# A change to a kernel

A Trainium2 kernel in Tile. Each change is traced through the code before it is run; then its result is given, and at the end why.

## The inputs

From the reference program:

~~~python
D_MODEL = 1024
BATCH = 1
SEQ = 256
DEPTH = 2
DEC_BATCH = 1
DEC_SEQ = 1024
PAST_LEN = 512
GRID_W = 64
N_REC = (DEPTH + 1) // 2
N_ATT = DEPTH // 2
POOL_WIDTH = D_MODEL // 2
POOL_WINDOWS = (2, 4, 8, 16)
POOL_GROUPS = len(POOL_WINDOWS)
POOL_GROUP_DIM = POOL_WIDTH // POOL_GROUPS
REC_WIDTH = D_MODEL // 2
REC_HEAD_DIM = 128
REC_HEADS = REC_WIDTH // REC_HEAD_DIM
CHUNK = 16
REC_IN_WIDTH = 2 * POOL_WIDTH + 5 * REC_WIDTH
REC_OUT_IN = POOL_WIDTH + REC_WIDTH
ATT_HEAD_DIM = 128
ATT_HEADS = D_MODEL // ATT_HEAD_DIM
ATT_KV_HEADS = 2
ATT_WIDTH = ATT_HEADS * ATT_HEAD_DIM
KV_WIDTH = ATT_KV_HEADS * ATT_HEAD_DIM
ATT_IN_WIDTH = 2 * ATT_WIDTH + 2 * KV_WIDTH
AXIS_DIM = ATT_HEAD_DIM // 2
Q_BLOCK = 128
ROPE_THETA = 10000.0
EPS = 1e-6
F_MIN = 1e-6
kernel_name = "hybrid_pool_hgrn2_gqa_prefix_diffusion_step"
_drawn_inputs = setup_inputs
def setup_inputs(seed: int = 0) -> dict:
    key = jax.random.key(seed)
    ks = jax.random.split(key, 21)
    f32 = jnp.float32
    def nrm(k, shape, scale):
        return jax.random.normal(k, shape, f32) * scale
    D = D_MODEL
    return {
        "x_prompt": nrm(ks[0], (BATCH, SEQ, D), 1.0),
        "x_sample": nrm(ks[1], (DEC_BATCH, DEC_SEQ, D), 1.0),
        "c": nrm(ks[2], (DEC_BATCH, D), 1.0),
        "state_hgrn": nrm(ks[3], (DEC_BATCH, N_REC, 2, REC_HEADS, REC_HEAD_DIM, REC_HEAD_DIM), 0.5),
        "cache_k": nrm(ks[4], (DEC_BATCH, N_ATT, PAST_LEN, ATT_KV_HEADS, ATT_HEAD_DIM), 1.0),
        "cache_v": nrm(ks[5], (DEC_BATCH, N_ATT, PAST_LEN, ATT_KV_HEADS, ATT_HEAD_DIM), 1.0),
        "c_ctx": nrm(ks[6], (D,), 1.0),
        "ada_w": nrm(ks[7], (DEPTH, D, 3 * D), 0.5 * D ** -0.5),
        "ada_b": nrm(ks[8], (DEPTH, 3 * D), 0.02),
        "norm_pre": 1.0 + nrm(ks[9], (DEPTH, D), 0.05),
        "norm_post": 1.0 + nrm(ks[10], (DEPTH, D), 0.05),
        "rec_w_in": nrm(ks[11], (N_REC, D, REC_IN_WIDTH), D ** -0.5),
        "rec_lb_logits": nrm(ks[12], (N_REC, 2, REC_WIDTH), 0.1),
        "rec_head_norm": 1.0 + nrm(ks[13], (N_REC, REC_HEAD_DIM), 0.05),
        "pool_w": nrm(ks[14], (N_REC, POOL_GROUPS, POOL_GROUP_DIM, POOL_GROUP_DIM), POOL_GROUP_DIM ** -0.5),
        "pool_scale": 1.0 + nrm(ks[15], (N_REC, POOL_WIDTH), 0.05),
        "rec_w_out": nrm(ks[16], (N_REC, REC_OUT_IN, D), REC_OUT_IN ** -0.5),
        "att_w_in": nrm(ks[17], (N_ATT, D, ATT_IN_WIDTH), D ** -0.5),
        "att_q_norm": 1.0 + nrm(ks[18], (N_ATT, ATT_HEAD_DIM), 0.05),
        "att_k_norm": 1.0 + nrm(ks[19], (N_ATT, ATT_HEAD_DIM), 0.05),
        "att_w_out": nrm(ks[20], (N_ATT, ATT_WIDTH, D), ATT_WIDTH ** -0.5),
    }
def setup_inputs(seed=0):
    import zlib
    import numpy as np
    out = dict(_drawn_inputs(seed))
    spreads = {}
    factors = {'state_hgrn': 8.0,
     'norm_post': 2.858,
     'rec_head_norm': 4.735,
     'pool_scale': 5.469,
     'att_q_norm': 8.0}
    for name, (base, spread) in spreads.items():
        noise = np.random.default_rng([zlib.crc32(name.encode()), seed]).standard_normal(out[name].shape)
        drawn = base * np.exp(spread * noise) if base else spread * noise
        out[name] = __import__('jax').numpy.asarray(drawn.astype(out[name].dtype))
    for name, factor in factors.items():
        out[name] = (out[name] * factor).astype(out[name].dtype)
    return out
~~~

## The kernel

This version passes the check below. Parts that the changes do not touch are left out, as marked.

~~~python
from contextlib import ExitStack
import concourse.bass as bass
import concourse.tile as tile
from concourse import mybir
from concourse._compat import with_exitstack
F32 = mybir.dt.float32
F32R = mybir.dt.float32r
I32 = mybir.dt.int32
U8 = mybir.dt.uint8
AF = mybir.ActivationFunctionType
ALU = mybir.AluOpType
AX = mybir.AxisListType
PSUM = bass.MemoryType.PSUM
DRAM = bass.MemoryType.DRAM
P = 128
D = 1024
KC = D // P
LAT = 1024
CTX = 256
TILES = ((0, 512), (512, 512), (1024, 256))
EPS = 1e-6
F_MIN = 1e-6
WINDOWS = (2, 4, 8, 16)
HEADS = 4
LEVELS = (1, 2, 4, 8, 16, 32, 64)
QHEADS = 8
HD = 128
PAST = 512
SCALE = HD ** -0.5
WPRI = 3000
# ... lines 31 to 42 stand in the diff
G_ORDER = (((0,), range(8)), ((2,), range(4)), ((2, 1), range(4, 8)), ((1,), range(4)))
MID_PB = 5
MID_P0 = 5
MID_A2 = 6
MID_PRI = 300
FPRI2 = 2000
POST_US = 3.2
POST_PC = (5.0, 5.0, 2.0)
# ... lines 51 to 58 stand in the diff
LOAD_AHEAD = 6
GATE_STEP = 2.6
GATE_US = 8.0
WIN_US = 14.0
SPLIT_AHEAD = 3
RSQRT_SEED = float(0x5F3759DF)
@with_exitstack
def kernel_body(
    ctx: ExitStack,
    tc: tile.TileContext,
    xT, cT, ada, ada_b, npre, npost, w0, lb, hnorm, pool_w, pool_s, w0o,
    w1q, w1g, w1o, qn, kn, ck, cv, st, ident_d, masks_d, rope_c, rope_s, edge_d,
    yT, nst, nk, nv,
):
# ... lines 73 to 75 left out
    cp = ctx.enter_context(tc.tile_pool(name="cp", bufs=1))
    dp = ctx.enter_context(tc.tile_pool(name="dp", bufs=1, space=DRAM))
    def const(name, src, shape):
        t = cp.tile(shape, F32, tag=name, name=name)
        dma(t, src)
# ... lines 81 to 87 left out
    def later(name, src, shape):
        t = cp.tile(shape, F32, tag=name, name=name)
        late_consts.append((t, src))
# ... lines 91 to 123 left out
    cat_d = [
        [[dp.tile([P, n], F32, tag=f"cat{l}_{k}_{i}", name=f"cat{l}_{k}_{i}") for i, (_, n) in enumerate(TILES)]
         for k in range(KC)] for l in range(2)
    ]
    x1_d = [[dp.tile([P, n], F32, tag=f"x1_{k}_{i}", name=f"x1_{k}_{i}") for i, (_, n) in enumerate(TILES)] for k in range(KC)]
    g_d = [[dp.tile([P, n], F32, tag=f"g_{k}_{i}", name=f"g_{k}_{i}") for i, (_, n) in enumerate(TILES)] for k in range(KC)]
    q_d = [[dp.tile([P, n], F32, tag=f"q_{k}_{i}", name=f"q_{k}_{i}") for i, (_, n) in enumerate(TILES)] for k in range(KC)]
    small = ctx.enter_context(tc.tile_pool(name="small", bufs=3))
    def rsqrt_cols(src, n, scale):
        v = small.tile([P, 16], F32, tag="rs_v", name="rs_v")[:, :n]
        V.tensor_scalar(v, src, scale, EPS, op0=ALU.mult, op1=ALU.add)
# ... lines 135 to 137 left out
        for _ in range(3):
# ... lines 139 to 149 left out
    def row_bcast(cols, nch, ps_bc, bc_tag):
        pb = ps_bc.tile([P, 512], F32, tag=bc_tag, name="pb")
        for c in range(nch):
            T.transpose(pb[:, c * P : (c + 1) * P], cols[:, c : c + 1].to_broadcast([P, P]), ident)
        return pb
# ... lines 155 to 219 left out
    def prenorm_apply(l, i, xs, pb, hh, hl, tp, ks=range(KC)):
        n = TILES[i][1]
        s = seq_of(i)
        for k in ks:
            t = tp.tile([P, 512], F32, tag="ht", name="ht")[:, :n]
            V.scalar_tensor_tensor(t, xs[k], a_pre[l][:, k, s : s + 1], pb[:, :n], op0=ALU.mult, op1=ALU.mult)
            A.activation(hh[k], t, AF.Identity, bias=mod[l][:, k, s : s + 1])
            V.scalar_tensor_tensor(hl[k], t, mod[l][:, k, s : s + 1], hh[k].bitcast(F32), op0=ALU.add, op1=ALU.subtract)
    def alloc_h(pool, l, lazy=False):
        def high_slot(i, k, dtype=F32R):
            return pool.tile([P, TILES[i][1]], dtype, tag=f"hh{i}_{k}", name=f"hh{l}_{i}_{k}")
        hh = [[None if lazy else high_slot(i, k) for k in range(KC)] for i in range(len(TILES))]
        hl = [[None] * KC for _ in TILES]
        def low_slot(i, k, dtype):
            return pool.tile([P, TILES[i][1]], dtype, tag=f"hl{i}_{k}", name=f"hl{l}_{i}_{k}")
        return hh, hl, low_slot, high_slot
    wp = ctx.enter_context(tc.tile_pool(name="wp", bufs=1))
    def raw_w(src, name="w_raw"):
        raw = wp.tile([P, 512], F32, tag="wr", name=name, bufs=3)
        dma(raw, src)
# ... lines 240 to 250 left out
    hp0_cm = tc.tile_pool(name="hp0", bufs=1)
    hp0 = hp0_cm.__enter__()
    hh, hl, low0, _ = alloc_h(hp0, 0)
    class Issue:
# ... lines 255 to 260 left out
        def spawn(self, prio, gen, delay=0.0):
            self.tasks.append([self.clock + delay, prio, gen])
        def run(self):
            while self.tasks or self.fills:
                best = None
                for t in self.tasks:
                    ok = t[0]() if callable(t[0]) else t[0] <= self.clock
                    if ok and (best is None or t[1] < best[1]):
                        best = t
                if best is not None:
                    r = next(best[2], None)
                    if r is None:
# ... lines 273 to 277 left out
                while self.fills and r == "end":
# ... lines 279 to 281 left out
                if r == "end" or r == "blocked":
# ... lines 283 to 287 left out
    def mm(out, lhsT, rhs, start, stop):
        T.matmul(out, lhsT, rhs, start=start, stop=stop)
        n = 1
        for x in out.shape[1:]:
            n *= x
        iss.spend(max(n, 256) / 2370.0 if lhsT.dtype == F32R else max(n, 128) / 600.0)
    def transpose(out, src):
        T.transpose(out, src, ident)
        iss.spend(0.11)
    def load_half(w, src, half, pri=WPRI, **kw):
        with tc.high_priority(offset=pri):
            raw = raw_w(src[:, half * 512 : (half + 1) * 512])
            hi, lo = split_w(raw, **kw)
        w[0].extend(hi[:, k * P : (k + 1) * P] for k in range(4))
        w[1].extend(lo[:, k * P : (k + 1) * P] for k in range(4))
    def load_w(src, pri=WPRI, **kw):
        w = [], []
# ... lines 305 to 313 stand in the diff
            mm(ps, w[1][k], rh[k], False, k == KC - 1)
            if k < KC - 1:
                yield 0
        done(ps)
        yield 0
    def chunk_fills(chunks, load, first=None):
        w = first[0] if first else load(chunks[0][0])
        for j, (src, cond, tiles) in enumerate(chunks):
            while not cond():
                yield "blocked"
            nxt = load(chunks[j + 1][0]) if j + 1 < len(chunks) else None
            for make in tiles:
                yield from make(w)
            w = nxt
    iss = Issue()
    ch, cl = [[[None] * KC for _ in TILES] for _ in range(2)]
    def cat_split(i, k, raw, lo_eng):
        n = TILES[i][1]
        ch[i][k] = hp0.tile([P, n], F32R, tag=f"hh{i}_{k}", name=f"ch{i}_{k}")
        cl[i][k] = hp0.tile([P, n], F32R, tag=f"hl{i}_{k}", name=f"cl{i}_{k}")
        A.copy(ch[i][k], raw)
        lo_eng.tensor_tensor(cl[i][k], raw, ch[i][k].bitcast(F32), op=ALU.subtract)
    cat_raw, w_mid = [], []
# ... lines 337 to 345 stand in the diff
        masks = rp.tile([P, 7, P], U8, tag="masks", name="masks")
        ORDER = (1, 0, 2)
        seen = set()
        def has(*keys):
            return lambda: all(k in seen for k in keys)
        def r1(tag, i):
            return rp.tile([P, TILES[i][1]], F32, tag=f"{tag}_{i}", name=f"{tag}_{i}")
        def r2(tag, i):
            return rp.tile([P, 2, TILES[i][1]], F32, tag=f"{tag}_{i}", name=f"{tag}_{i}")
        def silu_evac(ps, out):
            A.activation(out, ps, AF.Sigmoid)
            V.tensor_tensor(out, ps, out, op=ALU.mult)
        def halves(ap, h):
            v = ap.rearrange("p (b two h) -> p b two h", two=2, h=h)
            return v[:, :, 0, :], v[:, :, 1, :]
        def cut(t, off, ln, lev):
            x = t[:, 0, off : off + ln]
            gap = t.ap[1][0]
            return bass.AP(x.tensor, x.offset, [list(x.ap[0]), [2 * lev, ln // (2 * lev)], [lev + gap, 2], [1, lev]])
        Q, F, VT, GT, GP, U, GOT = {}, {}, {}, {}, {}, {}, {}
# ... lines 366 to 372 stand in the diff
                G.tensor_scalar(k2[:, d, :], f[:, d, :], -1.0, 1.0, op0=ALU.mult, op1=ALU.add)
# ... lines 374 to 379 stand in the diff
            yield KD_US if h else KD0_US
            pl = lv.tile([P, 512], F32, tag="lv", name="lv_d")[:, :n]
            for c in range(nch):
                s = slice(c * P, (c + 1) * P)
                mm(pl[:, s], kd[:, s], q[:, s], True, True)
            A.copy(am, pl)
            tt, off = f, 0
            def kcopy(lev):
                kc = r1("KC", i)
# ... lines 389 to 395 stand in the diff
                    s = slice(c * P, (c + 1) * P)
                    mm(pl[:, s].rearrange("p (b two h) -> p b two h", two=2, h=lev), kc[:, s],
                       cut(q2, c * P, P, lev), True, True)
                nb = n // (2 * lev)
                gap = tt.ap[1][0]
                x = cut(k2, 0, n, lev)
                t0 = tt[:, 0, 1:2]
                tk = bass.AP(t0.tensor, t0.offset, [list(t0.ap[0]), [2, nb], [gap - 1, 2], [0, lev]])
                V.tensor_tensor(x, x, tk, op=ALU.mult)
                if lev < 64:
                    kc = kcopy(2 * lev)
                shp = [P, nb, lev]
                x = halves(q2[:, 1, :], lev)[1]
                V.tensor_tensor(x, x, halves(tt[:, 0, :], 1)[0].to_broadcast(shp), op=ALU.mult)
# ... lines 410 to 431 left out
            seen.add(("got", h, i))
        def vtrans(h, i):
# ... lines 434 to 436 left out
            pt = ms.tile([P, 512], F32, tag="ms", name="vtp")[:, :n]
# ... lines 438 to 440 left out
            seen.add(("v", h, i))
        def s_tile(tag):
            return rp.tile([P, P], F32, tag=tag, name=tag, bufs=6 if tag == "SF" else 9)
        def step(s_prev, a_col, u, tag):
            s_new = s_tile(tag)
            with tc.high_priority(offset=FPRI):
                if s_prev is None:
# ... lines 448 to 451 left out
        def out(h, i, sf, sb):
            n = TILES[i][1]
            nch = n // P
            _, q2, am, _ = GOT[h, i]
            yield has(("g", h, i))
            yield lambda: len([x for x in seen if x[0] == "sq"]) < 2
            v, g = VT[i], GT[i]
            seen.add(("sq", h, i))
            po = ms.tile([P, 512], F32, tag="ms", name="po")[:, :n]
            for c in range(nch):
                s = slice(c * P, (c + 1) * P)
                ops = [(v[:, s], am[:, s])]
                if sf[c] is not None:
                    ops.append((sf[c], q2[:, 1, s]))
                if sb[c] is not None:
# ... lines 467 to 473 left out
            seen.add(("out", h, i))
# ... lines 475 to 478 left out
            seen.discard(("sq", h, i))
# ... lines 480 to 482 left out
            pb = ms.tile([P, 512], F32, tag="ms", name="pb")[:, :n]
            for c in range(nch):
                transpose(pb[:, c * P : (c + 1) * P], y[:, c : c + 1].to_broadcast([P, P]))
            with tc.high_priority(offset=FPRI):
                V.tensor_tensor(g, g, pb, op=ALU.mult)
            dma(cat_d[0][4 + h][i], g)
            seen.add(("g_used", h, i))
        def finish(h):
            sf = [None] * 10
            sb = [None] * 10
            if h:
                yield has(*[("out", h - 1, i) for i in range(3)])
# ... lines 495 to 498 left out
            def update(i, d):
# ... lines 500 to 502 left out
                pt = ms.tile([P, 512], F32, tag="ms", name="kt_p")[:, :n]
# ... lines 504 to 510 left out
                pu = ms.tile([P, 512], F32, tag="ms", name="u_p")[:, :n]
# ... lines 512 to 527 left out
            yield has(("got", h, 1), ("v", h, 1))
            yield FIN_US
            back(1, (yield from update(1, 1)))
            uf1 = rp.tile([P, 512], F32, tag="UF", name="UF")
            A.copy(uf1, (yield from update(1, 0)))
            yield has(("got", h, 0), ("v", h, 0))
            back(0, (yield from update(0, 1)))
            fwd(0, (yield from update(0, 0)))
            yield 1.0
            iss.spawn(1, out(h, 0, sf[0:4], sb[0:4]))
            yield has(("out", h, 0))
            fwd(1, uf1)
            yield 1.0
            iss.spawn(1, out(h, 1, sf[4:8], sb[4:8]))
            yield has(("got", h, 2), ("v", h, 2))
            tot = GOT[h, 2][3]
            uf = yield from update(2, 0)
            sf[9] = step(None, None, uf[:, 0:P], "SF")
            fin_f = step(sf[9], tot[:, 0, 1:2], uf[:, P : 2 * P], "SF")
            ub = yield from update(2, 1)
# ... lines 548 to 552 left out
            iss.spawn(1, out(h, 2, [None, sf[9]], [sb[8], None]))
# ... lines 554 to 557 left out
        def pool_tail(g):
            w = WINDOWS[g]
            hw = w // 2
            yield has(*[("u", g, i) for i in range(3)])
            u = U[0]
            E_ = G if g else V
            for i in (0, 1, 2):
                n = TILES[i][1]
                src, st_, tog = u[:, pos[i] - hw : pos[i] + n + hw - 1], 1, 0
                span = n + w - 1
                while st_ < w:
                    span -= st_
                    b = rp.tile([P, 528], F32, tag=f"pb{tog}", name=f"pb{tog}")[:, :span]
                    E_.tensor_tensor(b, src[:, :span], src[:, st_ : st_ + span], op=ALU.add)
                    src, st_, tog = b, st_ * 2, 1 - tog
                if i != 1:
                    E_.tensor_tensor(src[:, 0:hw], src[:, 0:hw], edge[:, g, 0:hw], op=ALU.mult)
                if i != 0 and hw > 1:
                    e = src[:, n - hw + 1 : n]
# ... lines 577 to 579 left out
                d = rp.tile([P, 528], F32, tag=f"pb{tog}", name="pd")[:, :n]
                V.scalar_tensor_tensor(
                    d, src[:, :n], 1.0 / w, u[:, pos[i] : pos[i] + n], op0=ALU.mult, op1=ALU.subtract)
                if i == 2:
                    seen.add(("u_used", g))
                yield PT_US
                yield has(("gp", g, i))
                pp = ms.tile([P, 512], F32, tag="ms", name="pp")[:, :n]
# ... lines 588 to 593 left out
                seen.add(("gp_used", g, i))
        MENG = V
        AENG = {mybir.EngineType.PE}
        def modulations():
            for l, jb in ((0, 4), (0, 5), (1, 2), (1, 0), (1, 3), (1, 1)):
                acc = [rp.tile([P, 512], F32, tag=f"macc{s}", name=f"macc{s}") for s in range(2)]
                for k in range(KC):
                    raw = ada_tile(l, jb, k, rp, "ada", 2)
                    for s in range(2):
                        if k == 0:
                            MENG.tensor_scalar(acc[s], raw, sil_c[:, k, s : s + 1], None, op0=ALU.mult)
                        else:
                            MENG.scalar_tensor_tensor(
                                acc[s], raw, sil_c[:, k, s : s + 1], acc[s], op0=ALU.mult, op1=ALU.add)
                    yield MOD_US
                pm = sm.tile([P, 16], F32, tag="sm", name="pm")[:, :8].rearrange("p (j s) -> p j s", s=2)
                for j in range(4):
                    for s in range(2):
                        mm(pm[:, j, s : s + 1], acc[s][:, j * P : (j + 1) * P], one_c, True, True)
                mod_bias(l, jb, pm)
                yield 0.0
# ... lines 615 to 629 stand in the diff
                    F[i] = r2("F", i)
                f = F[i][:, d, :]
                A.activation(f, ps, AF.Sigmoid)
# ... lines 633 to 647 stand in the diff
                silu_evac(ps, GT[i])
                seen.add(("g", h, i))
            cond = has(*[("g_used", h - 1, i) for i in range(3)]) if h else has(*[("h", i) for i in tiles])
            return w0[24 + h], cond, [pf(24 + h, i, lambda ps, i=i: done(i, ps)) for i in tiles]
        GROUPS = (3, 2, 1, 0)
        def c_u(g, tiles=(0, 1, 2)):
            def done(i, ps):
                if U.get("g") != g:
                    U["g"] = g
                    U[0] = rp.tile([P, UW], F32, tag="pu", name="pu")
                    for lo, hi in ((0, 8), (LOFF + LAT, COFF), (COFF + CTX, UW)):
                        G.memset(U[0][:, lo:hi], 0.0)
                A.copy(U[0][:, pos[i] : pos[i] + TILES[i][1]], ps)
                seen.add(("u", g, i))
            cond = has(("u_used", g + 1)) if g < 3 else has(*[("h", i) for i in tiles])
            return w0[g], cond, [pf(g, i, lambda ps, i=i: done(i, ps)) for i in tiles]
        def c_gp(g, tiles=(0, 1, 2)):
            def done(i, ps):
                GP[i] = r1("GP", i)
                silu_evac(ps, GP[i])
                seen.add(("gp", g, i))
                if g == 0 and i == 0:
                    raws = [t[:, j, :] for t in [r2(tag, 0) for tag in ("K2", "Q2", "F")] for j in range(2)]
                    raws += [r1(tag, 0) for tag in ("A", "V")]
                    for k in range(1, KC):
                        dma(raws[k], cat_d[0][k][0])
                        cat_split(0, k, raws[k], G)
                    cat_raw.append(raws[0])
# ... lines 676 to 682 stand in the diff
            (("Q", 0), ("KC", 0), ("KC", 1), ("pu", 2), ("F", 1), ("UF", 1)),
        )
        def ada_load(jb, half):
            raws = []
            for tag, i in SLOT_TAGS[half]:
                if tag in ("K2", "Q2", "F"):
                    t = r2(tag, i)
                    raws += [t[:, 0, :], t[:, 1, :]]
                elif tag in ("pu", "UF"):
                    t = rp.tile([P, i * 512], F32, tag=tag, name=tag)
                    raws += [t[:, x * 512 : (x + 1) * 512] for x in range(i)]
                else:
                    raws.append(r1(tag, i))
            for k in range(KC):
# ... lines 697 to 721 left out
        def x_rows(i, y):
            n = TILES[i][1]
            pb = ms.tile([P, 512], F32, tag="ms", name="pb")[:, :n]
            for c in range(n // P):
                transpose(pb[:, c * P : (c + 1) * P], y[:, c : c + 1].to_broadcast([P, P]))
            return pb
        def x_apply(i, pb, ks):
            n = TILES[i][1]
            s = seq_of(i)
            def low(k, t):
                hl[i][k] = low0(i, k, F32R)
                V.scalar_tensor_tensor(
                    hl[i][k], t, mod[0][:, k, s : s + 1], hh[i][k].bitcast(F32), op0=ALU.add, op1=ALU.subtract)
            held = None
            for k in ks:
                t = rp.tile([P, 512], F32, tag="kt", name="ht", bufs=2)[:, :n]
                V.scalar_tensor_tensor(t, x_of(i, k), a_pre[0][:, k, s : s + 1], pb, op0=ALU.mult, op1=ALU.mult)
                A.activation(hh[i][k], t, AF.Identity, bias=mod[0][:, k, s : s + 1])
                if held:
                    low(*held)
                held = (k, t)
            low(*held)
# ... lines 744 to 747 left out
                mm(pr[g : g + 32], sil_w[:, k, :], raws[k], k < 4, k >= 4)
                yield pause
            row = r1("GP", 0)
            A.copy(row, pr)
            yield 1.0
            pm = sm.tile([P, 16], F32, tag="sm", name="pm")[:, :8].rearrange("p (j s) -> p j s", s=2)
            for j in range(4):
                mm(pm[:, j, :], row[:, j * P : (j + 1) * P], pick, True, True)
            mod_bias(0, jb, pm)
        def small_loads():
            dma(pw_t, pool_w)
            dma(edge, edge_d)
            for t, src in late_consts:
                dma(t, src)
# ... lines 762 to 768 stand in the diff
            r2_ = ada_load(2, 0)
            x_load(1)
            r0_ = ada_load(0, 1)
            acc = rp.tile([P, 512], F32, tag="macc0", name="xacc")
            x_squares(1, acc, V)
            yield from mod_rows(2, r2_, 0.0)
            mod_pre(0, 0)
            lower_bounds()
            for j in range(3):
                load_part(j, 0)
            r3_ = ada_load(3, 0)
            r1_ = ada_load(1, 2)
            load_part(0, 1)
            load_part(1, 1)
# ... lines 783 to 785 left out
            for _ in range(XC_STEP):
                yield next(rows)
            y = x_cols(1, acc)
            yield from rows
            pb = x_rows(1, y)
            x_apply(1, pb, range(4))
            yield from mod_rows(3, r3_, 0.0)
            mod_pre(0, 1)
            seen.add("h1a")
            small_loads()
            yield 1.0
            yield from mod_rows(1, r1_, 0.0)
            x_apply(1, pb, range(4, 8))
            acc0 = rp.tile([P, 512], F32, tag="macc1", name="xacc")
            x_squares(0, acc0, V)
            yield 2.0
            seen.add(("h", 1))
            yield X0_WAIT
            y = x_cols(0, acc0)
# ... lines 805 to 817 stand in the diff
            while "h1a" not in seen:
                yield "blocked"
            gens = [make(w) for make, w, _ in parts]
            for j in range(3):
                for _ in range(4):
                    next(gens[j])
                    yield 0
                if j == 0:
                    load_part(2, 1)
            while ("h", 1) not in seen:
                yield "blocked"
            for j in range(3):
                yield from gens[j]
                if j == 0:
                    first.append(load_w(c_v(0)[0], act_hi=True))
        rest = (0, 2)
        chunks = [c(x, (1,)) for c, x in ((c_v, 0), (c_g, 0), (c_u, 3), (c_gp, 3))]
        chunks += [c_q(0, rest), c_f(0, 0, rest), c_f(0, 1, rest), c_v(0, rest)]
        for h in range(HEADS):
            g = 3 - h
            if h:
                chunks += [c_q(h), c_f(h, 0), c_f(h, 1), c_v(h)]
            ts = (0, 1, 2) if h else rest
            chunks += [c_u(g, ts), c_gp(g, ts), c_g(h, ts)] if h < 3 else [c_g(h), c_u(g), c_gp(g)]
            for j, i in enumerate(ORDER):
                iss.spawn(3 + j, levels(h, i))
# ... lines 844 to 850 stand in the diff
    AENG = {mybir.EngineType.PE, mybir.EngineType.DVE}
    with ExitStack() as es, tc.manual_schedule(engines=AENG):
        phase_a(es)
    hp_cm = tc.tile_pool(name="hp1", bufs=1, side="right", reuse_waits="tile")
    hp = hp_cm.__enter__()
    hh1, hl1, low1, high1 = alloc_h(hp, 1, lazy=True)
    MIDENG = {mybir.EngineType.PE}
    def mid_phase(es):
        ent = es.enter_context
        rp = ent(tc.tile_pool(name="rm", bufs=1, reuse_waits="tile"))
        pj = ent(tc.tile_pool(name="m_pj", bufs=4, space=PSUM, reuse_waits="tile"))
        bc = ent(tc.tile_pool(name="m_bc", bufs=2, space=PSUM, reuse_waits="tile"))
        sm = ent(tc.tile_pool(name="m_sm", bufs=1, space=PSUM, reuse_waits="tile"))
        seen = set()
        def has(*keys):
            return lambda: all(k in seen for k in keys)
# ... lines 867 to 877 left out
        def out_done(o, i, ps):
# ... lines 879 to 888 left out
            if o == KC - 1:
                iss.spawn(1 + i, post_chain(i))
        def stats(src, n):
            nch = n // P
            pc = sm.tile([P, 16], F32, tag="sm", name="pc")[:, :nch]
            for c in range(nch):
                mm(pc[:, c : c + 1], src[:, c * P : (c + 1) * P], inv_d, True, True)
# ... lines 896 to 898 left out
            pb = bc.tile([P, 512], F32, tag="bc", name="pb")[:, :n]
            for c in range(nch):
                transpose(pb[:, c * P : (c + 1) * P], y[:, c : c + 1].to_broadcast([P, P]))
            return pb
        def post_chain(i):
# ... lines 904 to 906 left out
            pb = yield from stats(acc[i], n)
            a2 = ring("acc", n, 3)
            for k in range(KC):
# ... lines 910 to 912 left out
                V.scalar_tensor_tensor(y, y, g_post[0][:, k, s : s + 1], pb, op0=ALU.mult, op1=ALU.mult)
# ... lines 914 to 922 left out
            pb = yield from stats(a2, n)
            for k in range(KC):
                y = y_of(i, k)
                t = ring("ht", n, 2)
                V.scalar_tensor_tensor(t, y, a_pre[1][:, k, s : s + 1], pb, op0=ALU.mult, op1=ALU.mult)
# ... lines 928 to 933 left out
            seen.add(("h", i))
# ... lines 935 to 940 left out
        def po(o, i):
            return lambda w: proj_fill(pj, f"po_{i}_{o}", i, w, ch[i], cl[i], lambda ps: out_done(o, i, ps))
        def pg(o, i):
            return lambda w: proj_fill(pj, f"pg_{i}_{o}", i, w, hh1[i], hl1[i], lambda ps: g_done(o, i, ps))
# ... lines 945 to 947 left out
        for tiles, os in OUT_ORDER:
            chunks += [(w0o[o], has(), [po(o, i) for i in tiles]) for o in os]
        for tiles, os in G_ORDER:
            cond = has(*[("h", i) for i in tiles])
            chunks += [(w1g[o], cond, [pg(o, i) for i in tiles]) for o in os]
        iss.fills.append(chunk_fills(chunks, lambda src: load_w(src, act_hi=True), w_mid))
        iss.run()
# ... lines 955 to 957 left out
    kvp = tc.tile_pool(name="kv", bufs=1, reuse_waits="tile")
# ... lines 959 to 971 left out
    def load_block(col):
        whs, wls = [], []
        for kk in range(KC // 2):
            with tc.high_priority(offset=WPRI):
                raw = raw_w(w1q[col, :, kk * 512 : (kk + 1) * 512])
# ... lines 977 to 980 left out
    def tok_steps(ps, i, c, w, ks=range(KC)):
        s = slice(c * P, (c + 1) * P)
        for k in ks:
# ... lines 984 to 994 left out
    def phase_b(es):
        ent = es.enter_context
        rp = ent(tc.tile_pool(name="rb", bufs=2, reuse_waits="tile"))
        pj = ent(tc.tile_pool(name="b_pj", bufs=5, space=PSUM, reuse_waits="tile"))
        tr = ent(tc.tile_pool(name="b_tr", bufs=3, space=PSUM, reuse_waits="tile"))
        seen = set()
        def has(*keys):
            return lambda: all(k in seen for k in keys)
# ... lines 1003 to 1011 left out
        def t256(tag, bufs=2):
# ... lines 1013 to 1082 left out
        def block(b):
            def make(i):
                def gen(w):
                    nch = TILES[i][1] // P
                    zs = []
                    ss = small.tile([P, 8], F32, tag="ss", name="ss")[:, : 2 * nch]
                    new = lambda c: pj.tile([P, 512], F32, tag="pj", name=f"tok_{b}_{i}_{c}")[:, :256]
                    begun = [new(c) for c in range(nch)] if i == 1 else []
                    for ks in (range(4), range(4, 6)) if begun else ():
                        for c in range(nch):
                            yield from tok_steps(begun[c], i, c, w, ks)
                    for c in range(nch):
                        ps = begun[c] if begun else new(c)
                        yield from tok_steps(ps, i, c, w, range(6 if begun else 0, KC))
                        z = t256("zr", 8)
                        A.copy(z, ps)
                        sq = t256("sq", 3)
                        A.activation(sq, ps, AF.Square)
                        V.tensor_reduce(
                            ss[:, 2 * c : 2 * c + 2], sq.rearrange("p (h d) -> p h d", d=HD), axis=AX.X, op=ALU.add)
                        zs.append(z)
                        yield 0
                    iss.spawn(b, normed(b, i, zs, ss))
                return gen
            return b, has(), [make(i) for i in (2, 0, 1)]
        def vgen(i, c):
            def gen(w):
                ps = pj.tile([P, 512], F32, tag="pj", name=f"v_{i}_{c}")[:, :256]
                yield from tok_steps(ps, i, c, w)
# ... lines 1112 to 1115 left out
        iss.spawn(9, cache(), 10.0)
        chunks = [block(b) for b in range(5)] + [(5, has(), [vgen(i, c) for i, c in vwork[:VSPLIT]])]
        iss.fills.append(chunk_fills(chunks, load_block))
        iss.run()
# ... lines 1120 to 1123 left out
    def phase_c(es):
        ent = es.enter_context
        rp = ent(tc.tile_pool(name="rc", bufs=2, reuse_waits="tile"))
        ss = ent(tc.tile_pool(name="c_s", bufs=4, space=PSUM, reuse_waits="tile"))
        pt_p = ent(tc.tile_pool(name="c_pt", bufs=2, space=PSUM, reuse_waits="tile"))
        po_p = ent(tc.tile_pool(name="c_po", bufs=2, space=PSUM, reuse_waits="tile"))
# ... lines 1130 to 1155 left out
        def unit_setup(hd, parts):
            rows = parts[-1][4] + 1
            u = dict(hd=hd, parts=parts, rows=rows, sps=[])
# ... lines 1159 to 1161 left out
        def score_part(u, x):
            hd = u["hd"]
            qc, gi, ko, kn_, row = u["parts"][x]
# ... lines 1165 to 1175 left out
        def expo_bias(u):
            u["nm"] = u["mx"]
            if u["rows"] == 1:
                u["nm"] = small.tile([P, 1], F32, tag="nm", name="nm")
                V.tensor_reduce(u["nm"], u["mx"][:, : len(u["parts"])], axis=AX.X, op=ALU.max, negate=True)
        def expo_part(u, x):
            qc, gi, ko, kn_, row = u["parts"][x]
# ... lines 1183 to 1185 left out
        def transpose_part(u, x):
            hd = u["hd"]
            if "pth" not in hd:
                if not late:
                    hp_cm.__exit__(None, None, None)
                    rt_cm = tc.tile_pool(name="rt", bufs=2, side="right", reuse_waits="tile")
# ... lines 1192 to 1199 left out
            qc, gi, ko, kn_, row = u["parts"][x]
# ... lines 1201 to 1219 left out
        def low_part(u):
            if u["lo"] is not None:
                u["lo"]()
                u["lo"] = None
        def totals(hd):
# ... lines 1225 to 1238 left out
            rd = dp.tile([n], F32, tag=f"rd{hd['h']}_{hd['i']}", name=f"rd{hd['h']}_{hd['i']}")
# ... lines 1240 to 1242 left out
        def gate_out(hd):
            if "rb" in hd:
                G.tensor_tensor(hd["g"], hd["g"], hd["rb"], op=ALU.mult)
            else:
                pb = pt_p.tile([P, 512], F32, tag="pt", name="pb")
                for c in range(hd["n"] // P):
                    T.transpose(pb[:, c * P : (c + 1) * P], hd["rcol"][:, c : c + 1].to_broadcast([P, P]), ident)
                V.tensor_tensor(hd["g"], hd["g"], pb, op=ALU.mult)
            dma(cat_d[1][hd["h"]][hd["i"]], hd["g"])
        def values(hd):
            n, groups = hd["n"], hd["groups"]
            kcs = [(gi, b) for gi, (_, kn_) in enumerate(groups) for b in range(kn_ // P)]
# ... lines 1255 to 1277 left out
        def v_items(i, c):
            def steps():
                ps = po_p.tile([P, 512], F32, tag="po", name=f"v_{i}_{c}")[:, :256]
                yield from tok_steps(ps, i, c, vw)
# ... lines 1282 to 1290 left out
        for j in range(len(work) + 1):
            cur = None
            if j < len(work):
                i, h, x = work[j]
                for i2, h2, _ in work[j : j + LOAD_AHEAD]:
                    if (i2, h2) not in heads:
                        heads[(i2, h2)] = head_setup(i2, h2)
                for i2, h2, _ in work[j : j + SPLIT_AHEAD]:
# ... lines 1299 to 1301 left out
            nt = len(prev["parts"]) if prev else 0
            ns = len(cur["parts"]) if cur else 0
# ... lines 1304 to 1317 left out
            while gated:
                gate_out(gated.pop())
            if prev:
                hd = prev["hd"]
                if (prev["parts"][-1][0] + 1) * P == hd["n"]:
# ... lines 1323 to 1329 left out
        while gated:
# ... lines 1331 to 1339 left out
    def wide(i):
        quad = lambda tag, dt: late[0].tile([P, 4, 512], dt, tag=tag, name=f"{tag}_{i}")
# ... lines 1342 to 1354 left out
    def fin_phase(es):
        ent = es.enter_context
        rp = ent(tc.tile_pool(name="rf", bufs=1, reuse_waits="tile"))
        pj = ent(tc.tile_pool(name="f_pj", bufs=4, space=PSUM, reuse_waits="tile"))
        bc = ent(tc.tile_pool(name="f_bc", bufs=2, space=PSUM, reuse_waits="tile"))
        sm = ent(tc.tile_pool(name="f_sm", bufs=1, space=PSUM, reuse_waits="tile"))
# ... lines 1361 to 1363 left out
        seen = set()
# ... lines 1365 to 1370 left out
        def later_tiles():
# ... lines 1372 to 1375 left out
            for k in range(KC):
                n = TILES[2][1]
                raw = rp.tile([P, n], F32, tag="craw", name="craw", bufs=3)
                hi, lo = [rp.tile([P, n], F32R, tag=f"{t}2_{k}", name=f"{t}2_{k}") for t in ("ch", "cl")]
# ... lines 1380 to 1384 left out
        def gates():
# ... lines 1386 to 1408 left out
            seen.add("gate")
        def post_chain(i):
# ... lines 1411 to 1420 left out
            yield lambda: "gate" in seen
            pb = bc.tile([P, 512], F32, tag="bc", name="pb")[:, :n]
            for c in range(nch):
                transpose(pb[:, c * P : (c + 1) * P], r[:, c : c + 1].to_broadcast([P, P]))
            for k in range(KC):
                y = ys[i, k]
                V.scalar_tensor_tensor(y, y, g_post[1][:, k, s : s + 1], pb, op0=ALU.mult, op1=ALU.mult)
# ... lines 1428 to 1437 left out
        def done(o, i, ps):
            n = TILES[i][1]
            if i < 2:
                y = quads[i][o // 4][:, o % 4, :]
            else:
                y = y2[o // 2][:, o % 2, :]
            ys[i, o] = y
            with tc.high_priority(offset=FPRI2):
                sq = ring("sq", n, 3) if o else ring("acc", n, 2)
                acc.setdefault(i, sq)
                A.activation(sq, ps, AF.Square)
                A.copy(y, ps)
            if o:
                (V if i == 2 else G).tensor_tensor(acc[i], acc[i], sq, op=ALU.add)
            if o == KC - 1:
                iss.spawn(i, post_chain(i))
        def loader(key):
            if w_first:
                return w_first.pop()
            return load_w(w1o[key[0]], act_hi=True, lo_eng=V if key[1] == (2,) else G)
        def po(o, i):
            return lambda w: proj_fill(pj, f"po_{i}_{o}", i, w, fh[i], fl[i], lambda ps: done(o, i, ps))
        iss.spawn(9, later_tiles())
        iss.spawn(8, gates())
        always = lambda: True
        chunks = [((o, i), always, [po(o, x) for x in i]) for i, os in FIN_ORDER for o in os]
        iss.fills.append(chunk_fills(chunks, loader))
        iss.run()
    with fin_stack, ExitStack() as es, tc.manual_schedule(engines={mybir.EngineType.PE}):
        fin_phase(es)
_INS = ["xT", "cT", "ada", "ada_b", "npre", "npost", "w0", "lb", "hnorm", "pool_w", "pool_s", "w0o",
        "w1q", "w1g", "w1o", "qn", "kn", "ck", "cv", "st", "ident", "masks", "rope_c", "rope_s", "edge"]
_OUTS = [("yT", (P, KC, LAT + CTX)), ("nst", (2, HEADS, P, P)), ("nk", (CTX, 256)), ("nv", (CTX, 256))]
def _constants():
# ... lines 1472 to 1481 left out
    col = (t % 64).astype(np.float32)
    inv = np.float32(10000.0) ** (-np.arange(0, 64, 2, dtype=np.float32) / np.float32(64))
    inv = inv.astype(np.float32)
    ang = np.concatenate([row[:, None] * inv[None, :], col[:, None] * inv[None, :]], axis=-1)
# ... lines 1486 to 1497 left out
def _layout(i):
# ... lines 1499 to 1503 left out
    out = {
# ... lines 1505 to 1510 left out
        "w0": cols(f["rec_w_in"][0]),
# ... lines 1512 to 1527 left out
def kernel(**inputs):
    import numpy as np
    import concourse.bacc as bacc
    from concourse.bass_utils import run_bass_kernel_spmd
# ... lines 1532 to 1534 left out
    for name in _INS:
        a = data[name]
        arrays[f"in_{name}"] = a
        args.append(nc.dram_tensor(f"in_{name}", a.shape, mybir.dt.from_np(a.dtype), kind="ExternalInput").ap())
    for name, shape in _OUTS:
        args.append(nc.dram_tensor(f"out_{name}", shape, F32, kind="ExternalOutput").ap())
# ... lines 1541 to 1550 left out
~~~

## The check

Each version is built for the chip and then run in the instruction-level simulator with its race detector on. The run must end, and the outputs must be finite and agree with the reference within bounds. A version can fail by a data race, a semaphore race, a deadlock, NaN or inf, wrong values, a read of memory that it has not written, or a refusal by the build. The simulator fills memory that was never written with NaN and refuses most reads of bytes that still belong to an earlier tile. Tile gives a tile its slot at its first write; tiles of one tag take their slots in the order in which the code first writes them, while other ready work may be reordered; a deadlock over slots is found when the kernel is built. The race detector takes semaphore waits and drains, with what follows from them, as order. Queue order serves between TensorE's matmuls and transposes, except in the row-tile case below; on another engine it does not order a compute instruction's write after an earlier compute instruction's read, whatever the distance. It also counts as data races, when nothing orders them, two engines on one PSUM bank and 32-partition quadrant, reads included; two matmuls from different row tiles of one tiling mode into one bank and quadrant; and two Pool instructions in which different Q7 cores both read or both write the same 16 partitions, the cores being counted from each operand's start partition. A wait on an engine's compute instruction covers its earlier compute instructions. Most reads of SBUF or PSUM bytes last written under another tensor's name are refused, padding included.

## Change 1, to the kernel above

~~~diff
--- before.py
+++ after.py
@@ -31,12 +31,12 @@
 VSPLIT = 7
 VLEFT = 1
 XC_STEP = 4
-X0_WAIT = 8.5
-X2_WAIT = 12.0
+X0_WAIT = 5.0
+Q2_US = 4.0
 PT_US = 6.5
 KT_US = 1.2
 PB_US = 4
-FIN_US = 2
+FIN_US = 3.2
 VT_US = 1.5
 PC_US = 2.5
 OUT_ORDER = (((0,), range(8)), ((2, 1), range(4)), ((2,), range(4, 8)), ((1,), range(4, 8)))
@@ -51,8 +51,9 @@
 FIN_ORDER = (((0,), range(8)), ((1, 2), range(2)), ((1,), range(2, 8)), ((2,), range(2, 8)))
 WXB = 10
 FPRI = 300
-KD0_US = 18
-KD_US = 5
+KD0_US = 6
+KD_US = 6.5
+L1_US = 2.4
 ROPE_US = 14
 LEV_US = 7
 MOD_US = 6
@@ -305,9 +306,9 @@
         for half in range(2):
             load_half(w, src, half, pri, **kw)
         return w
-    def proj_fill(pool, name, i, w, rh, rl, done):
+    def proj_fill(pool, name, i, w, rh, rl, done, tag="pj"):
         n = TILES[i][1]
-        ps = pool.tile([P, 512], F32, tag="pj", name=name)[:, :n]
+        ps = pool.tile([P, 512], F32, tag=tag, name=name)[:, :n]
         for k in range(KC):
             mm(ps, w[0][k], rh[k], k == 0, False)
             mm(ps, w[0][k], rl[k], False, False)
@@ -337,9 +338,9 @@
     def phase_a(es):
         ent = es.enter_context
         rp = ent(tc.tile_pool(name="ra", bufs=1, reuse_waits="tile"))
-        pj = ent(tc.tile_pool(name="a_pj", bufs=3, space=PSUM, reuse_waits="tile"))
+        pj = ent(tc.tile_pool(name="a_pj", bufs=2, space=PSUM, reuse_waits="tile"))
         lv = ent(tc.tile_pool(name="a_lv", bufs=2, space=PSUM, reuse_waits="tile"))
-        ms = ent(tc.tile_pool(name="a_ms", bufs=2, space=PSUM, reuse_waits="tile"))
+        ms = ent(tc.tile_pool(name="a_ms", bufs=3, space=PSUM, reuse_waits="tile"))
         sm = ent(tc.tile_pool(name="a_sm", bufs=1, space=PSUM, reuse_waits="tile"))
         pw_t = rp.tile([P, 4, P], F32, tag="pw", name="pw_t")
         edge = rp.tile([P, 4, 16], F32, tag="edge", name="edge")
@@ -366,7 +367,7 @@
         def levels(h, i):
             n = TILES[i][1]
             nch = n // P
-            yield has(("f", h, 1, i), ("out", h - 1, i)) if h else has(("f", h, 1, i), ("h", 2))
+            yield has(("f", h, 1, i), ("out", h - 1, i)) if h else has(("f", h, 1, i))
             q, f = Q[i], F[i]
             k2 = r2("K2", i)
             for d in range(2):
@@ -374,6 +375,7 @@
             kd = r1("KC", i)
             G.tensor_tensor(kd, k2[:, 0, :], k2[:, 1, :], op=ALU.add)
             q2 = r2("Q2", i)
+            yield 0.0 if h else Q2_US
             V.tensor_tensor(q2[:, 0, :], q, f[:, 1, :], op=ALU.mult)
             V.tensor_tensor(q2[:, 1, :], q, f[:, 0, :], op=ALU.mult)
             am = r1("A", i)
@@ -389,7 +391,7 @@
                 A.copy(kc.rearrange("p (b two h) -> p b two h", two=2, h=lev), cut(k2, 0, n, lev))
                 return kc
             kc = kcopy(1)
-            yield 1.0
+            yield L1_US
             for li, lev in enumerate(LEVELS):
                 pl = lv.tile([P, 512], F32, tag="lv", name=f"lv_{lev}")[:, :n]
                 for c in range(nch):
@@ -615,15 +617,21 @@
             mod_post(0)
             mod_pre(1, 0)
             mod_pre(1, 1)
-        def pf(oc, i, done):
-            return lambda w: proj_fill(pj, f"pj_{oc}_{i}", i, w, hh[i], hl[i], done)
+        def pf(oc, i, done, key=None, spare=False):
+            def make(w):
+                while key is not None and key not in seen:
+                    yield "blocked"
+                yield from proj_fill(ms if spare else pj, f"pj_{oc}_{i}", i, w, hh[i], hl[i], done, "ms" if spare else "pj")
+            return make
+        def after(kind, h, i):
+            return (kind, h - 1, i) if h else None
         def c_q(h, tiles=ORDER):
             def done(i, ps):
                 Q[i] = r1("Q", i)
                 silu_evac(ps, Q[i])
-            cond = has(*[("got", h - 1, i) for i in range(3)]) if h else has(*[("h", i) for i in tiles])
-            return w0[8 + h], cond, [pf(8 + h, i, lambda ps, i=i: done(i, ps)) for i in tiles]
-        def c_f(h, d, tiles=ORDER):
+            cond = has() if h else has(*[("h", i) for i in tiles])
+            return w0[8 + h], cond, [pf(8 + h, i, lambda ps, i=i: done(i, ps), after("got", h, i)) for i in tiles]
+        def c_f(h, d, tiles=ORDER, spare=False):
             col = d * 4 + h
             def done(i, ps):
                 if d == 0:
@@ -633,15 +641,16 @@
                 A.activation(f, f, AF.Identity, bias=lo_b[:, col : col + 1], scale=one_lo[:, col : col + 1])
                 G.tensor_scalar(f, f, F_MIN, 1.0, op0=ALU.max, op1=ALU.min)
                 seen.add(("f", h, d, i))
-            cond = has(*[("got", h - 1, i) for i in range(3)]) if h else has(*[("h", i) for i in tiles])
-            return w0[12 + col], cond, [pf(12 + col, i, lambda ps, i=i: done(i, ps)) for i in tiles]
+            cond = has() if h else has(*[("h", i) for i in tiles])
+            return w0[12 + col], cond, [
+                pf(12 + col, i, lambda ps, i=i: done(i, ps), after("got", h, i), spare) for i in tiles]
         def c_v(h, tiles=ORDER):
             def done(i, ps):
                 VT[i] = r1("V", i)
                 A.copy(VT[i], ps)
                 iss.spawn(2, vtrans(h, i))
-            cond = has(*[("out", h - 1, i) for i in range(3)]) if h else has(*[("h", i) for i in tiles])
-            return w0[20 + h], cond, [pf(20 + h, i, lambda ps, i=i: done(i, ps)) for i in tiles]
+            cond = has() if h else has(*[("h", i) for i in tiles])
+            return w0[20 + h], cond, [pf(20 + h, i, lambda ps, i=i: done(i, ps), after("out", h, i)) for i in tiles]
         def c_g(h, tiles=(0, 1, 2)):
             def done(i, ps):
                 GT[i] = r1("G", i)
@@ -676,7 +685,8 @@
                 if g == 0 and i == 1:
                     w_mid.append(load_w(w0o[0], act_hi=True))
             cond = has(*[("gp_used", g + 1, i) for i in range(3)]) if g < 3 else has(*[("h", i) for i in tiles])
-            return w0[4 + g], cond, [pf(4 + g, i, lambda ps, i=i: done(i, ps)) for i in tiles]
+            return w0[4 + g], cond, [
+                pf(4 + g, i, lambda ps, i=i: done(i, ps), None if g or i else ("g_used", 3, 0)) for i in tiles]
         SLOT_TAGS = (
             (("K2", 0), ("Q2", 0), ("F", 0), ("K2", 1)),
             (("Q2", 1), ("A", 0), ("A", 1), ("V", 0), ("V", 1), ("G", 0), ("G", 1)),
@@ -762,7 +772,7 @@
             mf = rp.tile([P, 7, P], F32, tag="mf", name="mf")
             dma(mf, masks_d)
             G.tensor_scalar(masks, mf, 1.0, 0.0, op0=ALU.mult, op1=ALU.add)
-        parts = [(make, ([], []), src) for src, _, (make,) in (c_q(0, (1,)), c_f(0, 0, (1,)), c_f(0, 1, (1,)))]
+        parts = [(make, ([], []), src) for src, _, (make,) in (c_q(0, (1,)), c_f(0, 0, (1,)), c_f(0, 1, (1,), True))]
         def load_part(j, half):
             load_half(parts[j][1], parts[j][2], half, 0, act_hi=True)
         def opening():
@@ -805,13 +815,18 @@
             acc2 = rp.tile([P, 512], F32, tag="macc0", name="xacc")[:, :CTX]
             x_squares(2, acc2, V)
             yield 3.5
-            x_apply(0, x_rows(0, y), range(KC))
-            seen.add(("h", 0))
+            pb = x_rows(0, y)
+            x_apply(0, pb, range(4))
             yield 4.0
             y = x_cols(2, acc2)
-            yield X2_WAIT
-            x_apply(2, x_rows(2, y), range(KC))
-            yield 1.0
+            yield 2.0
+            x_apply(0, pb, range(4, 8))
+            seen.add(("h", 0))
+            yield 8.0
+            pb = x_rows(2, y)
+            for ks in (range(4), range(4, 8)):
+                x_apply(2, pb, ks)
+                yield 4.0
             seen.add(("h", 2))
         first = []
         def opening_fill():
@@ -844,7 +859,7 @@
             iss.spawn(0, finish(h))
             iss.spawn(8, pool_tail(g))
         iss.spawn(0, opening())
-        iss.spawn(9, modulations(), 95.0)
+        iss.spawn(9, modulations(), 150.0)
         iss.fills.append(opening_fill())
         iss.fills.append(chunk_fills(chunks, lambda src: load_w(src, act_hi=True), first))
         iss.run()
~~~

### Trace

1. Hunks in order, without judgement.
 - Constants: `X0_WAIT`, `FIN_US`, `KD0_US`, `KD_US` change; `Q2_US` and `L1_US` are new; `X2_WAIT` goes.
 - `proj_fill`: a `tag` parameter for its PSUM tile.
 - PSUM pools of phase a: `a_pj` 3 to 2, `a_ms` 2 to 3.
 - `levels`: head 0 stops waiting for `("h", 2)`. A yield appears between `kd` and the `q2` products, and the yield after `kcopy(1)` changes.
 - `pf`, `after`, `c_q`, `c_f`, `c_v`: the per-chunk condition becomes a per-tile key, and `c_f` gains `spare`.
 - `c_gp`: tile 0 of group 0 waits for `("g_used", 3, 0)`.
 - `parts`: the third opening projection uses tag `ms`.
 - `opening`: `x_apply` for tiles 0 and 2 is cut in halves that share one `pb`.
 - `modulations`: delay 95 to 150.

2. Constants. The printed use of `X2_WAIT` is removed together with its definition. `KD_US if h else KD0_US` and `0.0 if h else Q2_US` yield numbers, which `run` compares with the clock. These move emission order only; Tile derives its semaphores from the resulting order.

3. PSUM space. Each of these tiles pads to one bank: `pj` 2, `lv` 2, `ms` 3, `sm` 1, so 8 banks of 8. The sum was 3+2+2+1 = 8 before. No SBUF tile is added.

4. Spare projection. `proj_fill(ms if spare else pj, ..., "ms" if spare else "pj")` asks pool `ms` for tag `ms` with shape `[P, 512]` fp32, the shape of that ring's other printed tiles. For tile 1, n = 512, one 2 KiB bank. The first matmul has `k == 0` as start, and the last, with `w[1][7]`, has stop. No other live tile shares the bank, so the accumulation group is alone in its zero region, as the Trainium skill's PSUM page requires.

5. Does the opening block itself on slots? `opening_fill` runs four steps of each of three generators. Projections q and f0 take both `pj` banks and f1 takes one `ms` bank. The `pb` of `x_rows(1, y)` was allocated before `"h1a"`, and its last reads are in `x_apply(1, pb, range(4, 8))`, before `("h", 1)`. The pool of `pr` in `mod_rows` is left out. If it is `ms`, then pb, f1 and pr fill three slots exactly. If it is `pj`, what frees it is `A.copy(row, pr)`, emitted before `mod_rows` goes on. `yield 1.0` lets about two 0.65 us fill steps in before `mod_rows(1)`, so only q need be open by then. Neither case makes PE wait on its own later instruction.

6. The `pb` kept across yields. PE and DVE keep written order, so a PE write into `pb`'s slot placed before `x_apply(0, pb, range(4, 8))` would wait on a later DVE read. How many `ms` tiles can be first written in that window? The window is `yield 4.0` plus `yield 2.0`, and `opening` has priority 0. Counting from `("h", 1)`, the three generators need about 4 x 2.6 = 10.4 us (half of q, half of f0, all of f1) and V tile 1 another 5.2 us, so `vtrans(0, 1)` comes after about 15.6 us. The `x_rows(0, y)` call falls near 5.0 + 3.5 us plus column work, and its window ends near 14.5 us. At most this one `vtrans` tile lands inside, where two other slots exist. `finish(0)` needs `("got", 0, 1)`, which is 4 + 6 + 2.4 us and seven levels after f1. `pool_tail` needs all of `("u", g, i)`. The slot is not reclaimed early.

7. Tile 2's window is the `yield 4.0` between its halves. `out` cannot start, because `c_q(0, rest)` still waits for `("h", 2)` and finish 0 needs tile 0's keys. `update(1, 1)` needs seven levels first. After 4 us `opening` wins on priority. At most a late `vtrans` tile joins; three slots hold.

8. Does the split `x_apply` publish too soon? `("h", 0)` is added after the second half, and `("h", 2)` after both halves. `held` is local, and each half ends with `low(*held)`, so all eight `hl[i][k]` exist before a fill of that tile reads them. `y` of tile 0 is consumed by `x_rows(0, y)` before `x_cols(2, acc2)` rebinds it.

9. `levels(0, 1)` without `("h", 2)`. It reads `Q[1]` and `F[1]`, written by the opening projections before `("f", 0, 1, 1)`. It writes K2_1, KC_1, Q2_1 and A_1, which `ada_load` used through `SLOT_TAGS`. The last readers there are `mod_rows(3, r3_, 0.0)` for K2_1 and `mod_rows(1, r1_, 0.0)` for KC_1 and F_1, both before `("h", 1)`, while f1 finishes only after that key. `r0_`, holding Q2_1 and A_1, has its reader in left-out lines. `masks` is written in `small_loads`, also earlier. The scratch of `x_squares` is left out, so a clash with it cannot be checked.

10. The added yield in `levels`. `q2` is created before it and first written after. The next printed user of that tag is `levels(h, i)` for the next head, gated by `("out", h - 1, i)`. `q` and `f` are locals, so a later rebinding of `Q[i]` does not reach them.

11. Per-tile keys. For h = 1 the fills run q1, q0, q2, each behind `("got", 0, i)`; Q is read only by the two `q2` products before `got`, so the new write has no future reader to wait for. Does F start earlier than under the old condition? Fills are sequential, and `c_q` ends only after `("got", 0, 2)`, so `c_f` still starts after all three. V tile i waits for `("out", h - 1, i)`; `out` reads `VT[i]` as a local, and `finish` runs both updates of that tile before spawning its `out`. The last head follows the same keys.

12. Can the `Issue` loop stall? `out(h - 1, i)` needs `("g", h - 1, i)`, and c_g of that head comes earlier in `chunks`. `c_v(h)` tile 1 needs `out(h - 1, 1)`, whose inputs are all from head h-1. A blocked fill passes the same string as `chunk_fills` already did. Weight loading stays one chunk ahead: `w` and `nxt`.

13. With two `pj` banks, the third projection waits until one of the two before it has been evacuated. `silu_evac` is emitted in `done` before that third projection, so DVE order agrees. One case needs care: F's evacuation waits until the previous F is released. If `tot` in `GOT[h, i][3]` still lay in F, `finish`'s late reads would hold it, and two banks would stop PE sooner than three. The lines that build `tot` (410 to 431) are left out, so this remains open; earlier `q` fills also move `c_f` closer to `got`.

14. `c_gp(0)` tile 0. `out(3, 0)` adds `("g_used", 3, 0)` after `dma(cat_d[0][4 + h][i], g)`. The key thus precedes `dma(raws[k], cat_d[0][k][0])` for k = 7, and c_g(3) precedes this chunk. No cycle forms: `pool_tail(0)` waits for the fill, not the reverse. `cat_split` takes hh0 slots after the last tile-0 projection.

15. `modulations` at 150 first writes macc0 long after `acc2` was read by `x_cols(2, acc2)`. The loop runs until tasks are empty, so `mod_post(0)` still comes before the mid phase.

16. Weighing. No printed line gives an unordered access, an unwritten read or a bad operand. The open risk is a slot deadlock through F and the smaller `pj` ring. The riskiest new access is the second-half read of `pb`, closed by the third `ms` slot and the position of `x_apply(0, pb, range(4, 8))`. The forecast is a pass, with deadlock as the alternative.

Verdict before the run: it passes the check (chance of passing: 77 in 100).

### Result

The version passed the check. It also gave the right result on a Trainium2 chip.

## Why change 1 passed

A near version produced NaN or inf:

~~~text
NonfiniteError: cat0_7_0_116 has 65536 nan elements, 100%
~~~

From that version to this one:

~~~diff
--- before.py
+++ after.py
@@ -686,5 +686,6 @@
                     w_mid.append(load_w(w0o[0], act_hi=True))
             cond = has(*[("gp_used", g + 1, i) for i in range(3)]) if g < 3 else has(*[("h", i) for i in tiles])
-            return w0[4 + g], cond, [pf(4 + g, i, lambda ps, i=i: done(i, ps)) for i in tiles]
+            return w0[4 + g], cond, [
+                pf(4 + g, i, lambda ps, i=i: done(i, ps), None if g or i else ("g_used", 3, 0)) for i in tiles]
         SLOT_TAGS = (
             (("K2", 0), ("Q2", 0), ("F", 0), ("K2", 1)),
~~~

The riskiest read is in `c_gp`'s `done` for group 0, tile 0: `dma(raws[k], cat_d[0][k][0])` for k = 1 to 7. For k = 7 the tile is head 3's output, `cat_d[0][4 + h][i]`, written only in `out(3, 0)`, which then adds `("g_used", 3, 0)`. The key given to `pf` holds that projection back until that DMA has been written, so Tile sees a write to order the read after.

The near version passed no key. Its chunk condition, `("gp_used", 1, i)`, concerns pool group 1 and says nothing about head 3. The message names `cat0_7_0` with 65536 NaN elements: 128 x 512, the whole tile. It was read in written order before any write, and by the check's rule never-written memory holds NaN. Tile follows the code's order and cannot wait for a write that comes later.

In the kernel before the change no printed key covered this read either. The emission order that the clock and coarser conditions produced likely protected it. The per-tile keys and changed delays shift that order. Which of them caused the near failure was not run separately.

The trace in hindsight. The forecast was right. Step 14 decided it: it pairs the key with the DMA for k = 7. Step 16 ranked another access, `pb`, as riskiest.

Step 10: "The next printed user of that tag is `levels(h, i)` for the next head" is false for tile 0 of head 3, where the next user is the `r2(tag, 0)` staging in `c_gp`. Step 11: "Q is read only by the two `q2` products before `got`" is false; `mm(pl[:, s], kd[:, s], q[:, s], True, True)` reads it as well, before `got`.

The result settles the doubts of steps 5, 9 and 13 for this build: no slot deadlock and no scratch clash. Those three rested on left-out lines for `pr`, `x_squares` and `tot`.

To carry over. When a change to a clock-driven emission order loosens conditions or alters delays, check each read of a DRAM staging tile for a key that is added only after its write; a condition on another producer's progress does not cover it, unless that progress itself comes only after the write.
